# Tensor engine order around the first expert block: warm-up matmuls before the row transposes, the block-expert table placed inside the first up-projection, and the gate sums moved behind block 1's transposes

A Trainium2 kernel in raw Bass, reviewed for correctness before it was run.

## The reference

~~~python
import jax
import jax.numpy as jnp
from jax import lax
import numpy as np
D_MODEL = 1024
BATCH = 1
SEQ = 1024
DEPTH = 1
DEC_BATCH = 1
DEC_SEQ = 512
PAST_LEN = 128
MIX_WIDTH = D_MODEL
POOL_WIDTH = MIX_WIDTH // 2
HG_WIDTH = MIX_WIDTH - POOL_WIDTH
POOL_WINDOWS = (2, 4, 8, 16)
POOL_GROUPS = len(POOL_WINDOWS)
POOL_GROUP_DIM = POOL_WIDTH // POOL_GROUPS
HG_EXPAND = 128
HG_HEADS = HG_WIDTH // HG_EXPAND
HG_DK = HG_EXPAND
HG_DV = HG_WIDTH // HG_HEADS
CHUNK = 16
IN_COLS = POOL_WIDTH + 5 * HG_WIDTH
N_GROUPS = 4
EXPERTS_PER_GROUP = 8
N_EXPERTS = N_GROUPS * EXPERTS_PER_GROUP
TOP_K = 2
D_EXPERT = D_MODEL // 2
EXPERT_BLOCK = 128
EPS = 1e-6
kernel_name = 'hybrid_pool_hgrn2_hiermoe_encoder'
def rmsnorm(x, gain):
    xf = x.astype(jnp.float32)
    y = xf * lax.rsqrt(jnp.mean(xf * xf, axis=-1, keepdims=True) + EPS)
    return (y * gain.astype(jnp.float32)).astype(x.dtype)
def multiscale_pool(u, pool_w, pool_scale):
    B, S, _ = u.shape
    ug = u.astype(jnp.float32).reshape(B, S, POOL_GROUPS, POOL_GROUP_DIM)
    cs = jnp.concatenate([jnp.zeros((B, 1, POOL_GROUPS, POOL_GROUP_DIM), jnp.float32),
                          jnp.cumsum(ug, axis=1)], axis=1)
    t = jnp.arange(S)
    groups = []
    for gi, w in enumerate(POOL_WINDOWS):
        lo = jnp.clip(t - w // 2, 0, S)
        hi = jnp.clip(t + w // 2, 0, S)
        cs_g = cs[:, :, gi]
        window_sum = jnp.take(cs_g, hi, axis=1) - jnp.take(cs_g, lo, axis=1)
        count = (hi - lo).astype(jnp.float32)[None, :, None]
        groups.append(window_sum / count - ug[:, :, gi])
    pooled = jnp.stack(groups, axis=2)
    y = jnp.einsum('bsgc,gcd->bsgd', pooled, pool_w.astype(jnp.float32))
    y = y.reshape(B, S, POOL_WIDTH) * pool_scale.astype(jnp.float32)
    return y.astype(u.dtype)
def chunked_gated_recurrence(q, k, v, log_f):
    B, S, H, DK = q.shape
    DV = v.shape[-1]
    N = S // CHUNK
    def chunks(a):
        return a.reshape(B, N, CHUNK, H, a.shape[-1]).transpose(0, 3, 1, 2, 4)
    q, k, v, log_f = chunks(q), chunks(k), chunks(v), chunks(log_f)
    b = jnp.cumsum(log_f, axis=3)
    b_last = b[:, :, :, -1:, :]
    q_dec = q * jnp.exp(b)
    k_intra = k * jnp.exp(-b)
    k_state = k * jnp.exp(b_last - b)
    chunk_decay = jnp.exp(b_last[:, :, :, 0, :])
    tri_mask = jnp.tril(jnp.ones((CHUNK, CHUNK), dtype=bool))
    scores = jnp.einsum('bhncd,bhnsd->bhncs', q_dec, k_intra)
    scores = jnp.where(tri_mask, scores, 0.0)
    o_intra = jnp.einsum('bhncs,bhnse->bhnce', scores, v)
    def step(state, xs):
        q_c, k_c, v_c, dec_c = xs
        o_c = jnp.einsum('bhcd,bhde->bhce', q_c, state)
        state = dec_c[..., None] * state + jnp.einsum('bhcd,bhce->bhde', k_c, v_c)
        return state, o_c
    xs = (jnp.moveaxis(q_dec, 2, 0), jnp.moveaxis(k_state, 2, 0),
          jnp.moveaxis(v, 2, 0), jnp.moveaxis(chunk_decay, 2, 0))
    _, o_inter = lax.scan(step, jnp.zeros((B, H, DK, DV), jnp.float32), xs)
    o = o_intra + jnp.moveaxis(o_inter, 0, 2)
    return o.transpose(0, 2, 3, 1, 4).reshape(B, S, H, DV)
def hgrn2_mixer(u_q, u_ff, u_fb, u_i, u_g, lb_fwd, lb_bwd, hg_norm_gain):
    B, S, _ = u_q.shape
    def heads(a):
        return a.astype(jnp.float32).reshape(B, S, HG_HEADS, -1)
    q = jax.nn.silu(heads(u_q))
    v = heads(u_i)
    def gate(logit, lb):
        f = lb + (1.0 - lb) * jax.nn.sigmoid(logit.astype(jnp.float32))
        return heads(1.0 - f), heads(jnp.log(f))
    k_f, g_f = gate(u_ff, lb_fwd)
    k_b, g_b = gate(u_fb, lb_bwd)
    o_fwd = chunked_gated_recurrence(q, k_f, v, g_f)
    def rev(a):
        return jnp.flip(a, axis=1)
    o_bwd = rev(chunked_gated_recurrence(rev(q), rev(k_b), rev(v), rev(g_b)))
    o = o_fwd + o_bwd
    o = o * lax.rsqrt(jnp.mean(o * o, axis=-1, keepdims=True) + EPS) * hg_norm_gain.astype(jnp.float32)
    o = o.reshape(B, S, HG_WIDTH) * jax.nn.silu(u_g.astype(jnp.float32))
    return o.astype(u_q.dtype)
def hierarchical_moe(x, router_group_w, router_group_b, router_expert_w, router_expert_b, w1, w3, w2):
    B, S, D = x.shape
    T = B * S
    A = T * TOP_K
    xt = x.reshape(T, D)
    group_logits = (jnp.einsum('td,dg->tg', xt, router_group_w).astype(jnp.float32)
                    + router_group_b.astype(jnp.float32))
    group_prob = jax.nn.softmax(group_logits, axis=-1)
    _, grp = lax.top_k(group_logits, 1)
    grp_prob = jnp.take_along_axis(group_prob, grp, axis=1)
    expert_logits = (jnp.einsum('td,de->te', xt, router_expert_w).astype(jnp.float32)
                     + router_expert_b.astype(jnp.float32)).reshape(T, N_GROUPS, EXPERTS_PER_GROUP)
    in_group = jnp.take_along_axis(expert_logits, grp[:, :, None], axis=1)[:, 0]
    top_val, top_idx = lax.top_k(in_group, TOP_K)
    gate = jax.nn.softmax(top_val, axis=-1) * grp_prob
    expert_id = grp * EXPERTS_PER_GROUP + top_idx
    flat_e = expert_id.reshape(A).astype(jnp.int32)
    order = jnp.argsort(flat_e)
    sorted_e = flat_e[order]
    tok_sorted = (order // TOP_K).astype(jnp.int32)
    gate_sorted = gate.reshape(A)[order]
    counts = jnp.zeros((N_EXPERTS,), jnp.int32).at[flat_e].add(1)
    start = jnp.cumsum(counts) - counts
    padded = (counts + EXPERT_BLOCK - 1) // EXPERT_BLOCK * EXPERT_BLOCK
    pend = jnp.cumsum(padded)
    pstart = pend - padded
    dest = pstart[sorted_e] + jnp.arange(A, dtype=jnp.int32) - start[sorted_e]
    n_blocks = -(-A // EXPERT_BLOCK) + N_EXPERTS
    slot_tok = jnp.full((n_blocks * EXPERT_BLOCK,), T, jnp.int32).at[dest].set(tok_sorted)
    block_expert = jnp.minimum(
        jnp.searchsorted(pend, jnp.arange(n_blocks, dtype=jnp.int32) * EXPERT_BLOCK, side='right'),
        N_EXPERTS - 1)
    x_pad = jnp.concatenate([xt, jnp.zeros((1, D), xt.dtype)], axis=0)
    def expert_block(args):
        toks, e = args
        xb = x_pad[toks]
        h = jax.nn.silu(xb @ w1[e]) * (xb @ w3[e])
        return h @ w2[e]
    y_blocks = lax.map(expert_block, (slot_tok.reshape(n_blocks, EXPERT_BLOCK), block_expert))
    y_sorted = y_blocks.reshape(n_blocks * EXPERT_BLOCK, D)[dest]
    y = jax.ops.segment_sum(y_sorted * gate_sorted[:, None].astype(x.dtype), tok_sorted, num_segments=T)
    return y.reshape(B, S, D).astype(x.dtype)
def layer_lower_bounds(param):
    return jnp.cumsum(jax.nn.softmax(param.astype(jnp.float32), axis=0), axis=0)
def encoder_layer(x, w_in, w_out, pool_w, pool_scale, lb_fwd, lb_bwd, hg_norm_gain, norm_mix, norm_ffn,
                  router_group_w, router_group_b, router_expert_w, router_expert_b, w1, w3, w2):
    n = rmsnorm(x, norm_mix)
    u = jnp.einsum('bsd,de->bse', n, w_in)
    cuts = [POOL_WIDTH + j * HG_WIDTH for j in range(5)]
    u_pool, u_q, u_ff, u_fb, u_i, u_g = jnp.split(u, cuts, axis=-1)
    mix = jnp.concatenate([multiscale_pool(u_pool, pool_w, pool_scale),
                           hgrn2_mixer(u_q, u_ff, u_fb, u_i, u_g, lb_fwd, lb_bwd, hg_norm_gain)], axis=-1)
    x = x + jnp.einsum('bse,ed->bsd', mix, w_out)
    x = x + hierarchical_moe(rmsnorm(x, norm_ffn), router_group_w, router_group_b,
                             router_expert_w, router_expert_b, w1, w3, w2)
    return x
def trunk(x, w_in, w_out, pool_w, pool_scale, hg_lb_fwd, hg_lb_bwd, hg_norm_gain, norm_mix, norm_ffn,
          router_group_w, router_group_b, router_expert_w, router_expert_b,
          expert_w1, expert_w3, expert_w2, norm_final):
    lb_f = layer_lower_bounds(hg_lb_fwd)
    lb_b = layer_lower_bounds(hg_lb_bwd)
    for l in range(DEPTH):
        x = encoder_layer(x, w_in[l], w_out[l], pool_w[l], pool_scale[l], lb_f[l], lb_b[l], hg_norm_gain[l],
                          norm_mix[l], norm_ffn[l], router_group_w[l], router_group_b[l],
                          router_expert_w[l], router_expert_b[l], expert_w1[l], expert_w3[l], expert_w2[l])
    return rmsnorm(x, norm_final)
def setup_inputs(seed: int = 0) -> dict:
    key = jax.random.key(seed)
    ks = jax.random.split(key, 20)
    def nrm(k, shape, scale):
        return jax.random.normal(k, shape, jnp.float32) * scale
    return {
        'x_prompt': nrm(ks[0], (BATCH, SEQ, D_MODEL), 1.0),
        'x_sample': nrm(ks[1], (DEC_BATCH, DEC_SEQ, D_MODEL), 1.0),
        'w_in': nrm(ks[2], (DEPTH, D_MODEL, IN_COLS), D_MODEL ** -0.5),
        'w_out': nrm(ks[3], (DEPTH, MIX_WIDTH, D_MODEL), MIX_WIDTH ** -0.5),
        'pool_w': nrm(ks[4], (DEPTH, POOL_GROUPS, POOL_GROUP_DIM, POOL_GROUP_DIM), POOL_GROUP_DIM ** -0.5),
        'pool_scale': 1.0 + nrm(ks[5], (DEPTH, POOL_WIDTH), 0.02),
        'hg_lb_fwd': nrm(ks[6], (DEPTH + 1, HG_WIDTH), 0.5),
        'hg_lb_bwd': nrm(ks[7], (DEPTH + 1, HG_WIDTH), 0.5),
        'hg_norm_gain': 1.0 + nrm(ks[8], (DEPTH, HG_DV), 0.02),
        'norm_mix': 1.0 + nrm(ks[9], (DEPTH, D_MODEL), 0.02),
        'norm_ffn': 1.0 + nrm(ks[10], (DEPTH, D_MODEL), 0.02),
        'router_group_w': nrm(ks[11], (DEPTH, D_MODEL, N_GROUPS), D_MODEL ** -0.5),
        'router_group_b': nrm(ks[12], (DEPTH, N_GROUPS), 0.01),
        'router_expert_w': nrm(ks[13], (DEPTH, D_MODEL, N_EXPERTS), D_MODEL ** -0.5),
        'router_expert_b': nrm(ks[14], (DEPTH, N_EXPERTS), 0.01),
        'expert_w1': nrm(ks[15], (DEPTH, N_EXPERTS, D_MODEL, D_EXPERT), D_MODEL ** -0.5),
        'expert_w3': nrm(ks[16], (DEPTH, N_EXPERTS, D_MODEL, D_EXPERT), D_MODEL ** -0.5),
        'expert_w2': nrm(ks[17], (DEPTH, N_EXPERTS, D_EXPERT, D_MODEL), D_EXPERT ** -0.5),
        'norm_final': 1.0 + nrm(ks[18], (D_MODEL,), 0.02),
    }
def reference(x_prompt, x_sample, w_in, w_out, pool_w, pool_scale, hg_lb_fwd, hg_lb_bwd, hg_norm_gain,
              norm_mix, norm_ffn, router_group_w, router_group_b, router_expert_w, router_expert_b,
              expert_w1, expert_w3, expert_w2, norm_final):
    y_prompt = trunk(x_prompt, w_in, w_out, pool_w, pool_scale, hg_lb_fwd, hg_lb_bwd, hg_norm_gain,
                     norm_mix, norm_ffn, router_group_w, router_group_b, router_expert_w, router_expert_b,
                     expert_w1, expert_w3, expert_w2, norm_final)
    y_sample = trunk(x_sample, w_in, w_out, pool_w, pool_scale, hg_lb_fwd, hg_lb_bwd, hg_norm_gain,
                     norm_mix, norm_ffn, router_group_w, router_group_b, router_expert_w, router_expert_b,
                     expert_w1, expert_w3, expert_w2, norm_final)
    return (y_prompt, y_sample)
_drawn_inputs = setup_inputs
def setup_inputs(seed=0):
    import zlib
    import numpy as np
    out = dict(_drawn_inputs(seed))
    spreads = {}
    factors = {'pool_scale': 8.324,
     'hg_norm_gain': 11.744,
     'router_group_b': 15.991,
     'router_expert_b': 16.537,
     'norm_final': 8.404,
     'norm_ffn': 3.816}
    for name, (base, spread) in spreads.items():
        noise = np.random.default_rng([zlib.crc32(name.encode()), seed]).standard_normal(out[name].shape)
        drawn = base * np.exp(spread * noise) if base else spread * noise
        out[name] = jnp.asarray(drawn.astype(out[name].dtype))
    for name, factor in factors.items():
        out[name] = (out[name] * factor).astype(out[name].dtype)
    return out
~~~

## The kernel before

This version passed the check below.

Parts that the change does not touch are left out, as marked.

~~~python
import concourse.bass as bass
from concourse import mybir
from contextlib import ExitStack
P = 128
D = 1024
KT = D // P
T_PROMPT, T_SAMPLE = 1024, 512
T = T_PROMPT + T_SAMPLE
NT = T // P
GT = 512
NG = T // GT
BG = GT // P
HEADS = 4
SUB = 32
NSUB = P // SUB
WIDTH = 512
Q, FF, FB, OG, VAL = range(5)
SECTION_COLUMN = [1 * WIDTH, 2 * WIDTH, 3 * WIDTH, 5 * WIDTH, 4 * WIDTH]
SECTIONS = len(SECTION_COLUMN)
UNITS = SECTIONS * NG
POOLS = 4
POOL_UNITS = POOLS * NG
WINDOWS = (2, 4, 8, 16)
PAD = 8
POOL_W = T + 4 * PAD
XCH = 4
XK = KT // XCH
PARTS_OF_POOL = ((0, T_PROMPT), (T_PROMPT + 2 * PAD, T_SAMPLE))
EPS = 1e-6
FWD, BWD = 0, 1
STEPS = [(BWD, 2), (BWD, 1), (BWD, 0), (FWD, 0), (FWD, 1), (FWD, 2)]
NEW_SEQUENCE = {(BWD, 2), (BWD, 1), (FWD, 0), (FWD, 2)}
NS = len(STEPS)
BEFORE, PER_STEP = 3, 2
assert BEFORE + NS * PER_STEP == UNITS
W_LOADS = [(), (0,), (), (1,), (2,), (3, 4)]
PK = POOLS + HEADS - 2
HALF = 512
PARTS = 2 * NT
PARTS_FIRST, PARTS_OF_STEP = 3, (4, 4, 4, 4, 3, 2)
assert PARTS_FIRST + sum(PARTS_OF_STEP) == PARTS
def parts_of_step(n):
    first = PARTS_FIRST + sum(PARTS_OF_STEP[:n])
    return range(first, first + PARTS_OF_STEP[n])
N_GROUPS, PER_GROUP = 4, 8
NE = N_GROUPS * PER_GROUP
NLOG = N_GROUPS + NE
FE = 512
FT = FE // P
SURE = 0
CAPACITY = ((0, 128), (5, 112), (15, 104), (23, 96))
FEWER = 8
SOONER, LATER = slice(0, NT - 4), slice(NT - 4, NT)
MAIN_BLOCKS = NE
FIXED = MAIN_BLOCKS - 2
SIX = 6
LEAST, LESS = CAPACITY[-1][1] + 1, CAPACITY[-2][1] + 1
LATE = min(NE - 1, 2 * T // LEAST) - (CAPACITY[-1][0] - 1)
MAX_OVER = -(-(LATE + (2 * T - LATE * LEAST) // LESS) // SIX) * SIX
BIG, MORE = (1, 2), 32
BIG_BLOCKS = len(BIG)
MORE_ROWS = BIG_BLOCKS * MORE
ROWS = P + MORE
MORE_COLUMN = MAIN_BLOCKS + MAX_OVER + 2
BLOCK_COLUMNS = MORE_COLUMN + BIG_BLOCKS
def is_big(b):
    return isinstance(b, int) and b in BIG
def capacity(b):
    return planned(b) if isinstance(b, int) and b < FIXED else P
def planned(b):
    r = b if b < 2 else (NE - b // 2 if b % 2 else b // 2 + 1)
    return [rows for first, rows in CAPACITY if first <= r][-1]
HOT_BY = ("pool", "act", "pool", "dve", "act", "pool", "act", "dve")
def hot_by(c, engine):
    return HOT_BY[c % len(HOT_BY)] == engine
C_MIX, C_SCALE, C_GAIN, C_LB = 0, KT, KT + POOLS, KT + POOLS + 1
C_N = C_LB + 4 * HEADS
R_FFN, R_FINAL, R_BIAS = 0, D, 2 * D
R_N = 2 * D + NLOG
def pool_column(t):
    return PAD + t + (2 * PAD if t >= T_PROMPT else 0)
def static(i, value):
    return isinstance(i, int) and i == value
def trunk_program(nc, x_all, x_t, w_in, w_out, pool_w, cols, rows, edge_weights, router_w,
                  w1, w3, w2, out):
    f32, i32, u32 = mybir.dt.float32, mybir.dt.int32, mybir.dt.uint32
    ALU, ACT, AX = mybir.AluOpType, mybir.ActivationFunctionType, mybir.AxisListType
    ds = bass.ds
    def scratch(name, shape, dt=f32):
        return nc.dram_tensor(name, shape, dt, kind="Internal").ap()
    u_dram = scratch("u_dram", (HEADS * SECTIONS * P, T))
    mix_dram = scratch("mix_dram", (KT * P, T))
    part_dram = scratch("part_dram", (T, D))
    x1_dram = scratch("x1_dram", (T + P, D))
    xn_dram = scratch("xn_dram", (T + P, D))
    always, mixing = ExitStack(), ExitStack()
    def sb(stack, name, shape, dt=f32):
        return stack.enter_context(nc.sbuf_tensor(name, shape, dt))
    with always:
        def sem(name):
            return always.enter_context(nc.semaphore(name))
        bank = [always.enter_context(nc.psum_tensor(f"bank{i}", [P, 512], f32)) for i in range(8)]
        ident = sb(always, "ident", [P, P])
        ones = sb(always, "ones", [P, P])
        colc = sb(always, "colc", [P, C_N])
        eps_col = sb(always, "eps_col", [P, 1])
        ss = sb(always, "ss", [P, 2])
        rstd = sb(always, "rstd", [P, 2])
        wide = sb(always, "wide", [P, KT * T])
        mid = sb(always, "mid", [P, SECTIONS * KT * P])
        early = sb(always, "early", [P, 4 * POOL_W])
        class Region:
            def __init__(self, tensor):
                self.tensor, self.at = tensor, 0
            def take(self, *dims):
                n = 1
                for d in dims:
                    n *= d
# ... lines 119 to 150 left out
        region = Region(early)
        hot = region.take(2 * NT, P)
        hotb = region.take(2 * NT, BLOCK_COLUMNS)
        hotg = region.take(2 * NT, BLOCK_COLUMNS)
# ... lines 155 to 164 left out
        LW = NSUB * (P + SUB)
# ... lines 166 to 196 left out
        wup = sb(experts, "wup", [P, 2, 2, KT, FE])
        w1t, w3t = wup[:, :, 0, :, :], wup[:, :, 1, :, :]
        final = wup[:, :, :, :, :].rearrange("p s w k n -> p (s w k n)")[:, 0:NT * D].rearrange(
            "p (t d) -> p t d", d=D)
# ... lines 201 to 237 left out
        bcmp = sb(blockwise, "bcmp", [P, NE])
        bsum = sb(blockwise, "bsum", [P, 1])
        where = sb(blockwise, "where", [P, 2, NT])
        whole = sb(blockwise, "whole", [P, 3, 2 * NT], i32)
# ... lines 242 to 252 left out
        BANKED = (FT - 1) * ROWS
# ... lines 254 to 270 left out
        x0_loaded = [sem(f"x0_loaded{c}") for c in range(XCH)]
        x_loaded = [None] + [sem(f"x_loaded{g}") for g in range(1, NG)]
        wgain0_ready = sem("wgain0_ready")
        wgain_ready = sem("wgain_ready")
# ... lines 275 to 339 left out
        picks_ready = sem("picks_ready")
        tables_summed = sem("tables_summed")
        parts_ready = sem("parts_ready")
        hot_ready = sem("hot_ready")
# ... lines 344 to 348 left out
        sure_known = sem("sure_known")
        bexp_ready = sem("bexp_ready")
        blocks_known = sem("blocks_known")
        routed = sem("routed")
# ... lines 353 to 361 left out
        ymore_added = sem("ymore_added")
        w1_loaded = [sem(f"w1_loaded{s}") for s in range(2)]
        w3_loaded = [sem(f"w3_loaded{s}") for s in range(2)]
        w2_loaded = [sem(f"w2_loaded{s}") for s in range(2)]
        xgT_ready = sem("xgT_ready")
        xgT_copied = sem("xgT_copied")
        h1_ready = sem("h1_ready")
        h3_ready = sem("h3_ready")
        sil_ready = sem("sil_ready")
        hid_ready = sem("hid_ready")
        y_ready = sem("y_ready")
# ... lines 373 to 391 left out
        COUNTS, SURE_TOKENS, BLOCK_EXPERTS, TOKENS, GATES = range(1, 6)
        PROJ = bank[0:3]
        TK, TV, KV, SC, OUT = bank[3:8]
        XSUM = bank[7]
        MS = TV
        FIRST_CONSTS, CONSTS = 4, 10
# ... lines 398 to 400 left out
        class Chain:
            def __init__(self, eng, s):
                self.eng, self.sem, self.base, self.n, self.off, self.per = eng, s, 0, 0, None, 0
            def value(self):
                return self.base + self.n if self.off is None else self.off * self.per + (self.base + self.n)
            def link(self, ins):
                ins.then_inc(self.sem, 1)
# ... lines 408 to 414 left out
            def leave(self, iterations):
                assert self.n == self.per, (self.n, self.per)
                self.base, self.n, self.off = self.base + self.per * iterations, 0, None
        def heads_loop(eng, chain, body):
            chain.start()
# ... lines 420 to 443 left out
        def blocks_loop(eng, first, used, body):
            if first % 2:
                body(first, first % 2, capacity(first), capacity(first + 1))
                first += 1
            ends = [b for b in range(first + 2, FIXED - 2, 2)
                    if (capacity(b), capacity(b + 1)) != (capacity(b - 2), capacity(b - 1))]
            ends += [FIXED - 2, FIXED]
            for start, end in zip([first] + ends[:-1], ends):
# ... lines 452 to 462 left out
        FIRST_BEHIND = NT // 3 * 2 - 1
        SECOND_BEHIND = FIRST_BEHIND + 2
        POOL_TILE = FIRST_BEHIND - 1
        TILES_SOONER = 0
        SUMMED_AT = FIRST_BEHIND
        ROOT_ORDER = list(range(NT))
        ROOT_ORDER.insert(FIRST_BEHIND + 1, NT)
        ROOT_ORDER.insert(SECOND_BEHIND + 2, NT + 1)
        LAST_ROWS = planned(FIXED)
# ... lines 472 to 474 left out
        def _(sp):
# ... lines 476 to 575 left out
            sp.dma_start(w1t[:, 0, :, :].rearrange("p k n -> p (k n)"), w1[SURE * P:(SURE + 1) * P, :]
                         ).then_inc(w1_loaded[0], 16)
            sp.dma_start(w3t[:, 0, :, :].rearrange("p k n -> p (k n)"), w3[SURE * P:(SURE + 1) * P, :]
                         ).then_inc(w3_loaded[0], 16)
# ... lines 580 to 589 left out
            def load_expert(b, s, rows=P, coming=P):
                first = static(b, 1)
                e = sp.value_load(expert_of[0:1, ds(b, 1)], min_val=0, max_val=NE - 1)
                if not first:
                    sp.wait_ge(h1_ready, b - 1)
                sp.dma_start(w1t[:, s, :, :].rearrange("p k n -> p (k n)"), w1[ds(e * P, P), :]
                             ).then_inc(w1_loaded[s], 16)
                if not first:
                    sp.wait_ge(h3_ready, b - 1)
# ... lines 599 to 616 left out
            for i in range(NT // 2):
                if i < 2:
                    sp.wait_ge(h1_ready, used - 1)
                elif i < NT // 3:
                    sp.wait_ge(h3_ready, used - 1)
                else:
                    sp.wait_ge(h1_ready, used)
                sp.dma_start(final[:, 2 * i:2 * i + 2, :], x1_dram[2 * i * P:(2 * i + 2) * P, :].rearrange(
                    "(t p) d -> p t d", p=P)).then_inc(final_loaded[i if i < 2 else i // 2 + 1], 16)
# ... lines 626 to 632 left out
        def _(pool):
# ... lines 634 to 831 left out
            for i, (rows, x, t) in enumerate(((P, final[:, POOL_TILE, :], POOL_TILE),
                                              (LAST_ROWS, xg[0:LAST_ROWS, 0, :], NT))):
                pool.wait_ge(first_rstd_ready, i + 1)
                pool.tensor_scalar(x, x, fss[0:rows, 2, t:t + 1], None, ALU.mult).then_inc(first_scaled, 1)
                pool.wait_ge(first_scaled, 2 * i + 1)
                pool.tensor_tensor(x, x, rowc[0:rows, R_FINAL:R_FINAL + D], ALU.mult).then_inc(first_scaled, 1)
# ... lines 838 to 843 left out
            for s in range(2):
# ... lines 845 to 847 left out
                pool.indirect_dma_start(out=out[:, :],
                                        out_offset=bass.IndirectOffsetOnAxis(ap=sidx[0:LAST_ROWS, s:s + 1], axis=0),
                                        in_=xg[0:LAST_ROWS, s, :], in_offset=None).then_inc(last_stored, 16)
        @block.scalar
        def _(act):
# ... lines 853 to 964 left out
            chain.start()
            def square_sum(done, count, x, junk, signal):
                act.wait_ge(done, count)
                chain.link(act.activation(junk, x, ACT.Square, accum_out=ss[:, 0:1]))
                act.activation(ss[:, 1:2], ss[:, 0:1], ACT.Sqrt, bias=eps_col[:, 0:1],
# ... lines 970 to 1014 left out
            def expert_block(b, s, rows=P, coming=P, last=False):
                act.wait_ge(h1_ready, b + 1)
                ge(act, hid_ready, b)
                if is_big(b):
                    act.activation(sil_all[:, 0:BANKED], bank[2][:, 0:BANKED], ACT.Silu)
                    act.activation(sil_all[:, BANKED:], bank[4][:, 0:ROWS], ACT.Silu).then_inc(sil_ready, 1)
                else:
                    act.activation(sil, bank[2][:, :], ACT.Silu).then_inc(sil_ready, 1)
                if not last and not static(b, 0):
                    copy_xgT(b + 1)
# ... lines 1025 to 1057 left out
        def _(dve):
# ... lines 1059 to 1292 left out
            chain.start()
            def residual(t, s, between=None, meanwhile=None):
                dve.wait_ge(xres_loaded[s], t * 8 + (16 - 8 * s))
                if not (isinstance(t, int) and t < 2):
# ... lines 1297 to 1319 left out
            FAR = 1.0e30
# ... lines 1321 to 1389 left out
            link(dve.memset(sure_slot[:, :], 1.0))
            dve.wait_ge(tables_summed, COUNTS)
            link(dve.tensor_tensor_scan(sure_upto[:, :], sure_slot[:, :], bank[1][:, SURE * NT:(SURE + 1) * NT], 0.0,
                                        ALU.mult, ALU.add))
# ... lines 1394 to 1406 left out
            link(dve.tensor_tensor_scan(upto[:, :, :].rearrange("p e t -> p (e t)"),
                                        first_tile[:, :, :].rearrange("p e t -> p (e t)"),
                                        bank[1][:, 0:NT * NE], 0.0, ALU.mult, ALU.add))
            dve.wait_ge(tables_summed, SURE_TOKENS)
            link(dve.tensor_scalar(sure_free[:, :], bank[6][:, 0:1], 0.0, row_id[:, 0:1], ALU.is_equal, ALU.mult))
            link(dve.scalar_tensor_tensor(out=sure_free[:, :], in0=bank[6][:, 0:1], scalar=float(T),
# ... lines 1413 to 1463 left out
            link(dve.tensor_reduce(bsum[:, 0:1], bcmp[:, 0:NE], axis=AX.X, op=ALU.add))
            dve.tensor_scalar(bsum[:, 0:1], bsum[:, 0:1], float(NE - 1), None, ALU.min).then_inc(bexp_ready, 1)
            link(dve.tensor_tensor(bend[:, :], bend[:, :], bcount[:, :], ALU.subtract))
            link(dve.tensor_tensor(to_over[:, :], main_slot[:, :], cap[:, :], ALU.add))
# ... lines 1468 to 1482 left out
            link(dve.tensor_tensor(slots[:, :, :], slots[:, :, :], masked[:, :, :], ALU.add))
            dve.wait_ge(tables_summed, BLOCK_EXPERTS)
            dve.tensor_copy(expert_of[0:1, :], bank[5][0:1, 0:nb]).then_inc(blocks_known, 1)
            for j in range(2):
                link(dve.tensor_tensor(masked[:, :, :], pick[j][:, :, :], slots[:, :, :], ALU.mult))
# ... lines 1488 to 1494 left out
            for c in range(2 * NT):
                t = c % NT
                if hot_by(c, "dve"):
                    dve.tensor_scalar(hot[:, c, :], lane[:, :], parts[:, 1, c:c + 1], None, ALU.is_equal)
                dve.tensor_scalar(hotb[:, c, :], lane[:, 0:nb], parts[:, 0, c:c + 1],
                                  token_id[:, t:t + 1], ALU.is_equal, ALU.mult).then_inc(hot_ready, 1)
            def next_rows(b, s):
# ... lines 1502 to 1504 left out
            def hidden(b, s):
                dve.wait_ge(sil_ready, b + 1)
                dve.wait_ge(h3_ready, b + 1)
                ge(dve, y_ready, 2 * b - 2)
# ... lines 1509 to 1516 left out
            def copy_y(b, s):
                if not (isinstance(b, int) and b < 2):
                    dve.wait_ge(y_added[s], b * 8 - 8 * s)
                dve.tensor_copy(sidx[:, s:s + 1], token_of[:, ds(b, 1)])
                for half in range(2):
                    dve.wait_ge(y_ready, 2 * b + (half + 1))
                    dve.tensor_scalar(yst[:, s, half * 512:(half + 1) * 512], bank[5 + half][:, :],
                                      gate_of[:, ds(b, 1)], None, ALU.mult).then_inc(y_copied, 1)
            def copy_more():
                for half, source in enumerate((bank[7], bank[4])):
                    dve.wait_ge(ymore_ready, half + 1)
                    dve.tensor_scalar(ymore[0:MORE_ROWS, half * 512:(half + 1) * 512], source[0:MORE_ROWS, :],
                                      gate_more[0:MORE_ROWS, :], None,
                                      ALU.mult).then_inc(ymore_copied, 1)
            hidden(0, 0)
            dve.wait_ge(tables_summed, TOKENS)
            link(dve.tensor_scalar(slot_free[:, :], bank[1][:, 0:nb], 0.0, row_id[:, 0:1], ALU.is_equal, ALU.mult))
            link(dve.scalar_tensor_tensor(out=slot_free[:, :], in0=bank[1][:, 0:nb], scalar=float(T),
                                          in1=slot_free[:, :], op0=ALU.add, op1=ALU.add))
            dve.tensor_copy(token_of[:, :], slot_free[:, :]).then_inc(routed, 1)
# ... lines 1537 to 1539 left out
            for c in range(2 * NT):
                j, t = divmod(c, NT)
                dve.tensor_scalar(hotg[:, c, :], lane[:, 0:nb], parts[:, 0, c:c + 1],
                                  gate[:, t, j:j + 1], ALU.is_equal, ALU.mult).then_inc(hotg_ready, 1)
            next_rows(2, 0)
            used = dve.value_load(blocks_over[0:1, 0:1], min_val=0, max_val=MAX_OVER) + MAIN_BLOCKS
            dve.wait_ge(tables_summed, GATES)
            link(dve.tensor_copy(gate_of[:, :], bank[7][:, 0:nb]))
            dve.tensor_tensor(gate_more[:, :], gate_of[:, MORE_COLUMN:MORE_COLUMN + 1],
                              gate_of[:, MORE_COLUMN + 1:MORE_COLUMN + 2], ALU.add).then_inc(gates_known, 1)
# ... lines 1550 to 1560 left out
            copy_y(used - 3, 1)
            dve.tensor_scalar(last_ids[:, :], ident[:, :], slot_free[:, ds(used - 1, 1)], None,
                              ALU.mult).then_inc(last_ids_ready, 1)
            hidden(used - 2, 0)
# ... lines 1565 to 1576 left out
            def first_of_last():
                copy_y(used - 2, 0)
                dve.wait_ge(last_ids_spread, 1)
                first = slot_free[:, ds(used - 2, 1)]
                link(dve.tensor_scalar(same_token[:, :], bank[7][:, 0:P], first, None, ALU.is_equal))
                link(dve.tensor_reduce(twice[:, 0:1], same_token[:, 0:LAST_ROWS], axis=AX.X, op=ALU.add))
                link(dve.scalar_tensor_tensor(out=twice[:, 0:1], in0=first, scalar=float(T), in1=twice[:, 0:1],
# ... lines 1584 to 1616 left out
        def _(pe):
# ... lines 1618 to 1624 left out
            def pool_unit(g, c):
# ... lines 1626 to 1629 left out
                for k in range(KT):
                    if c == 0 and k % XK == 0:
                        wait_x(pe, g, k // XK)
                    last = pe.matmul(PROJ[j % 3][:, :], wsec[:, c, k, :], nT[:, k, g * GT:(g + 1) * GT],
                                     start=(k == 0), stop=(k == KT - 1))
                last.then_inc(gemm_done, 1)
            def mean_squares(g):
                pe.wait_ge(sum_ready, g + 1)
                ge(pe, rstd_ready, g)
                pe.matmul(XSUM[:, :], ones[:, :], square_sum[:, :], start=True, stop=True).then_inc(meansq_ready, 1)
            def bank_for_unit(h, u):
                sec, g = divmod(u, NG)
                if g == 0:
                    pe.wait_ge(w_loaded[sec], h * 16 + (32 if sec < POOLS else 16))
                if static(h, 0) and sec == 0:
                    pe.wait_ge(nT_ready, KT * (g + 1))
                if u >= 3:
# ... lines 1647 to 1656 left out
            def pool_map(c):
# ... lines 1658 to 1660 left out
                for g in range(NG):
                    ge(pe, pmix_ready, (c - 1) * NG + g + 1)
                    c0 = pool_column(g * GT)
                    pe.matmul(bank[3 + g][:, :], wpool[:, c, :], ptok[c][:, c0:c0 + GT],
                              start=True, stop=True).then_inc(py_ready, 1)
            for g in range(NG):
                for c in range(POOLS):
                    pool_unit(g, c)
                    if g == 0 and c in (0, POOLS - 1):
                        mean_squares(c and 1)
                    if g == 1 and c == 0:
                        mean_squares(2)
                    if g == NG - 1 and c > 1:
                        pool_map(c - 2)
            for u in range(UNITS):
# ... lines 1676 to 1678 left out
            def to_tokens(h, n):
# ... lines 1680 to 1683 left out
                if d == BWD:
                    ge(pe, rr_ready, h * NG)
                    pe.wait_ge(v_loaded[n], h * 16 + 16)
                    for b in range(BG):
                        pe.transpose(TV[:, b * P:(b + 1) * P], rin[:, n % 2, 2, b * P:(b + 1) * P], ident[:, :])
                for b in range(BG):
                    last = pe.transpose(TK[:, b * P:(b + 1) * P], kst[:, b * P:(b + 1) * P], ident[:, :])
                last.then_inc(kT_ready, 1)
            def scores(h, n):
# ... lines 1693 to 1695 left out
                for away in range(NSUB):
                    for b in range(BG):
                        for i in range(NSUB):
# ... lines 1699 to 1702 left out
                            last = pe.matmul(SC[k0:k0 + SUB, c0:c0 + SUB], lev[d][:, b, j * P + k0:j * P + k0 + SUB],
                                             qs[:, c0:c0 + SUB], start=True, stop=True, tile_position=(0, k0))
                last.then_inc(sc_ready, 1)
            def updates(h, n):
# ... lines 1707 to 1709 left out
                for b in range(BG):
                    last = pe.matmul(KV[:, b * P:(b + 1) * P], ktok[:, b, :], vtok[:, g * BG + b, :],
                                     start=True, stop=True)
                last.then_inc(kv_ready, 1)
            def block_outputs(h, n):
# ... lines 1715 to 1724 left out
                for b in range(BG):
                    cs = slice(b * P, (b + 1) * P)
                    if d == FWD:
                        pe.matmul(OUT[:, cs], vtok[:, g * BG + b, :], scsum[:, b, :], start=True, stop=False)
                    last = pe.matmul(OUT[:, cs], state[:, b if d == FWD else b + 1, :], qint[:, cs],
                                     start=(d == BWD), stop=True)
                last.then_inc(o_ready, 1)
            def mean_square(h, g):
# ... lines 1733 to 1735 left out
                ge(pe, rr_ready, h * NG + g)
                pe.matmul(MS[:, :], ones[:, :], osq[:, :], start=True, stop=True).then_inc(ms_ready, 1)
            def bank_for_part(v):
                t = v // 2
# ... lines 1740 to 1759 left out
            def recurrence(h):
# ... lines 1761 to 1776 left out
                for n, (d, g) in enumerate(STEPS):
# ... lines 1778 to 1790 left out
                    else:
                        part_of_tile(v, 2, 4)
                    if d == FWD and g > 0:
                        mean_square(h, g - 1)
                    if more:
# ... lines 1796 to 1807 left out
            def project_half(t, s, half):
                if half == 0:
                    pe.wait_ge(mixt_loaded[s], t * 8 + (16 - 8 * s))
                if not (isinstance(t, int) and t < 2):
                    pe.wait_ge(x1_ready, 2 * t - 3 + half)
                for k in range(PK, KT):
# ... lines 1814 to 1816 left out
            def transpose_tile(t, s):
# ... lines 1818 to 1820 left out
                for half in range(2):
                    ge(pe, xnT_copied, 2 * t + (half - 1))
                    for k in range(KT // 2):
                        c0 = (half * KT // 2 + k) * P
                        last = pe.transpose(bank[4 + half][:, k * P:(k + 1) * P], xnt[:, s, c0:c0 + P], ident[:, :])
                    last.then_inc(xnT_ready, 1)
            def by_column_tile(target, n, stationary, moving, first, final):
                for c0 in range(0, P, SUB):
                    last = pe.matmul(target[c0:c0 + SUB, 0:n], stationary[:, c0:c0 + SUB], moving,
                                     start=first, stop=final, tile_position=(0, c0))
                return last
            def route_tile(t):
                pe.wait_ge(xnT_copied, 2 * t + 2)
                ge(pe, logits_ready, t)
                for k in range(KT):
                    last = by_column_tile(bank[6], NLOG, xnT[:, k, :], rw[:, k, :], k == 0, k == KT - 1)
                last.then_inc(router_ready, 1)
            project_half(0, 0, 0)
            mean_square(HEADS - 1, NG - 1)
            project_half(0, 0, 1)
            project_half(1, 1, 0)
            project_half(1, 1, 1)
            for t in range(2, 4):
                project_half(t, t % 2, 0)
                transpose_tile(t - 2, t % 2)
                project_half(t, t % 2, 1)
                route_tile(t - 2)
            with pe.Fori(2, NT // 2) as i:
                for s in range(2):
                    project_half(2 * i + s, s, 0)
                    transpose_tile(2 * i + (s - 2), s)
                    project_half(2 * i + s, s, 1)
                    route_tile(2 * i + (s - 2))
            for s in range(2):
                transpose_tile(NT - 2 + s, s)
                route_tile(NT - 2 + s)
            for i, ts in enumerate((SOONER, LATER)):
                pe.wait_ge(picks_ready, i + 1)
                pe.matmul(bank[0][:, ts.start * NE:ts.stop * NE], before[:, :],
                          work[:, ts, :].rearrange("p t e -> p (t e)"), start=True, stop=True)
                last = pe.matmul(bank[1][:, 0:NT * NE].rearrange("p (e t) -> p e t", t=NT)[:, :, ts], ones[:, :],
                                 work[:, ts, :].rearrange("p t e -> p e t"), start=True, stop=True)
            last.then_inc(tables_summed, 1)
            for t in range(NT):
                pe.wait_ge(sure_hot_ready, t // (NT // 2) + 1)
                last = by_column_tile(bank[6], 1, hot[:, t, :], sure_ids[:, t:t + 1], t == 0, t == NT - 1)
            last.then_inc(tables_summed, 1)
            nb = BLOCK_COLUMNS
            def transpose_rows(b, s, rows=P):
                pe.wait_ge(xg_loaded[s], b * 8 + (16 - 8 * s))
                for half in range(2):
                    ge(pe, xgT_copied, 2 * b + (half - 1))
                    for k in range(KT // 2):
                        c0 = (half * KT // 2 + k) * P
                        last = pe.transpose(rows_bank(b, half)[:, k * P:k * P + rows], xg[0:rows, s, c0:c0 + P],
                                            ident[0:rows, 0:rows])
                    last.then_inc(xgT_ready, 1)
            def up(b, s, rows, weights, loaded, out_bank, free, done):
                big = is_big(b)
                if big:
                    rows = ROWS
                    pe.wait_ge(xmoreT_copied, BIG.index(b) + 1)
                pe.wait_ge(loaded[s], b * 8 + (16 - 8 * s))
                ge(pe, free, b)
                for f in range(FT):
                    target, at = bank[out_bank], f * rows if big else f * P
                    if big and f == FT - 1:
                        target, at = bank[4 if out_bank == 2 else 7], 0
                        if out_bank == 3:
                            pe.wait_ge(gates_known, 1)
                    for k in range(KT):
                        wide_tile = P // 2 if rows < P else P
                        for c0 in range(0, P, wide_tile):
                            last = pe.matmul(target[c0:c0 + wide_tile, at:at + rows],
                                             weights[:, s, k, f * P + c0:f * P + c0 + wide_tile], xgT[:, k, 0:rows],
                                             start=(k == 0), stop=(k == KT - 1), tile_position=(0, c0))
                last.then_inc(done, 1)
            def first_up(b, s, rows):
                pe.wait_ge(xgT_copied, 2 * b + 2)
                up(b, s, rows, w1t, w1_loaded, 2, sil_ready, h1_ready)
            def second_up(b, s, rows):
                up(b, s, rows, w3t, w3_loaded, 3, hid_ready, h3_ready)
            def down(b, s, targets=None):
                pe.wait_ge(w2_loaded[s], b * 8 + (16 - 8 * s))
                pe.wait_ge(hid_ready, b + 1)
                for half, target in enumerate(targets or (bank[5], bank[6])):
                    if not targets:
                        ge(pe, y_copied, 2 * b + (half - 1))
                    for k in range(FT):
                        last = pe.matmul(target[:, :],
                                         hid_big[s][:, k, 0:P] if is_big(b) else hidT[s][:, k, :],
                                         w2t[:, s, k, half * 512:(half + 1) * 512],
                                         start=(k == 0), stop=(k == FT - 1))
                    last.then_inc(y_ready, 1)
            transpose_rows(0, 0)
            first_up(0, 0, capacity(0))
            pe.wait_ge(bexp_ready, 1)
            pe.matmul(bank[5][0:1, 0:nb], bsum[:, 0:1], ident[:, 0:nb], start=True, stop=True).then_inc(tables_summed, 1)
            second_up(0, 0, capacity(0))
            for c in range(2 * NT):
                pe.wait_ge(hot_ready, c + 1)
                if hot_by(c, "pool"):
                    pe.wait_ge(hotrow_ready, sum(hot_by(b, "pool") for b in range(c + 1)))
                if hot_by(c, "act"):
                    pe.wait_ge(hotact_ready, sum(hot_by(b, "act") for b in range(c + 1)))
                last = by_column_tile(bank[1], nb, hot[:, c, :], hotb[:, c, :], c == 0, c == 2 * NT - 1)
            last.then_inc(tables_summed, 1)
            def sum_gates(c0, c1):
                for c in range(c0, c1):
                    pe.wait_ge(hotg_ready, c + 1)
                    last = by_column_tile(bank[7], nb, hot[:, c, :], hotg[:, c, :], c == 0, c == 2 * NT - 1)
                if c1 == 2 * NT:
                    last.then_inc(tables_summed, 1)
            pe.wait_ge(blocks_known, 1)
            down(0, 0)
            sum_gates(0, 2 * NT)
            pe.wait_ge(routed, 1)
            used = pe.value_load(blocks_over[0:1, 0:1], min_val=0, max_val=MAX_OVER) + MAIN_BLOCKS
            def transpose_more():
                pe.wait_ge(xmore_loaded, 16)
                for k in range(KT):
                    last = pe.transpose(bank[4][:, k * MORE_ROWS:(k + 1) * MORE_ROWS],
                                        xmore[0:MORE_ROWS, k * P:(k + 1) * P], ident[0:MORE_ROWS, 0:MORE_ROWS])
                last.then_inc(xmoreT_ready, 1)
            def down_more():
                for b in BIG:
                    pe.wait_ge(w2_loaded[b % 2], b // 2 * 16 + 16)
                pe.wait_ge(hid_ready, BIG[-1] + 1)
                for half, target in enumerate((bank[7], bank[4])):
                    for k in range(FT):
                        for i, b in enumerate(BIG):
                            s, c0 = b % 2, i * MORE
                            last = pe.matmul(target[c0:c0 + MORE, :], hid_big[s][:, k, P:ROWS],
                                             w2t[:, s, k, half * 512:(half + 1) * 512],
                                             start=(k == 0), stop=(k == FT - 1), tile_position=(0, c0))
                    last.then_inc(ymore_ready, 1)
            transpose_rows(1, 1)
            transpose_more()
            first_up(1, 1, capacity(1))
            second_up(1, 1, capacity(1))
            transpose_rows(2, 0)
            def expert_step(b, s, rows=P, coming=P):
                first_up(b, s, rows)
                second_up(b, s, rows)
                transpose_rows(b + 1, 1 - s, coming)
                down(b - 1, 1 - s)
            expert_step(2, 0, coming=capacity(3))
            down_more()
            blocks_loop(pe, 3, used, expert_step)
            down(used - 3, 1)
            first_up(used - 2, 0, LAST_ROWS)
            second_up(used - 2, 0, LAST_ROWS)
            transpose_rows(used - 1, 1)
            pe.wait_ge(last_ids_ready, 1)
            pe.matmul(bank[7][:, 0:P], ones[:, :], last_ids[:, :], start=True, stop=True).then_inc(last_ids_spread, 1)
            down(used - 2, 0)
            first_up(used - 1, 1, LAST_ROWS)
            second_up(used - 1, 1, LAST_ROWS)
            pe.wait_ge(first_rows_known, 1)
            down(used - 1, 1, (bank[4], bank[7]))
            pe.wait_ge(first_rows_known, 1)
            for half in range(2):
                pe.wait_ge(y_copied, 2 * used - 3 + half)
                pe.matmul(bank[2 + half][0:LAST_ROWS, :], same_token[0:LAST_ROWS, 0:LAST_ROWS],
                          yst[0:LAST_ROWS, 0, half * 512:(half + 1) * 512], start=True, stop=True).then_inc(both_ready, 1)
def kernel(**inputs):
    import numpy as np
    import concourse.bacc as bacc
    from concourse.bass_utils import run_bass_kernel_spmd as run
    nc = bacc.Bacc("TRN2", target_bir_lowering=False, num_devices=1)
    f32 = mybir.dt.float32
    a = {k: np.ascontiguousarray(v) for k, v in inputs.items()}
    cols = np.concatenate([a["norm_mix"].reshape(KT, P).T, a["pool_scale"].reshape(POOLS, P).T,
                           a["hg_norm_gain"].reshape(1, P).T,
                           a["hg_lb_fwd"].reshape(2 * HEADS, P).T, a["hg_lb_bwd"].reshape(2 * HEADS, P).T], axis=1)
    rows = np.concatenate([a["norm_ffn"].reshape(-1), a["norm_final"].reshape(-1),
                           a["router_group_b"].reshape(-1), a["router_expert_b"].reshape(-1)])
    edge = np.ones((POOLS, 2, PAD), np.float32)
    for c, w in enumerate(WINDOWS):
        t = np.arange(PAD)
        edge[c, 0] = w / (np.float32(1) * (t + w // 2 - np.clip(t - w // 2, 0, None)))
        edge[c, 1] = w / (np.float32(1) * (np.clip(t - PAD + w // 2, None, 0) - (t - PAD - w // 2)))
    x = np.concatenate([a["x_prompt"].reshape(-1, D), a["x_sample"].reshape(-1, D)])
    def by_partition(w, parts):
# ... lines 2005 to 2015 left out
    args = [nc.dram_tensor(k, v.shape, f32, kind="ExternalInput").ap() for k, v in arrays.items()]
    out = nc.dram_tensor("y", (T + 2 * P, D), f32, kind="ExternalOutput").ap()
# ... lines 2018 to 2021 left out
~~~

## The change

The change keeps the tensor engine busy through the routing phase. It runs five throwaway matmuls on one-hot data already on chip, so that the array's clock is up when the first expert block starts. It issues the small matmul that turns the block-expert column after the first quarter of block 0's up-projection, so the vector engine gets that table sooner. It also moves the gate sums behind the transposes of block 1 and of the extra rows, so those transposes do not wait for the gate one-hots.

~~~diff
--- before.py
+++ after.py
@@ -69,8 +69,9 @@
     return planned(b) if isinstance(b, int) and b < FIXED else P
 def planned(b):
     r = b if b < 2 else (NE - b // 2 if b % 2 else b // 2 + 1)
     return [rows for first, rows in CAPACITY if first <= r][-1]
+WARM = 5
 HOT_BY = ("pool", "act", "pool", "dve", "act", "pool", "act", "dve")
 def hot_by(c, engine):
     return HOT_BY[c % len(HOT_BY)] == engine
 C_MIX, C_SCALE, C_GAIN, C_LB = 0, KT, KT + POOLS, KT + POOLS + 1
@@ -1865,8 +1866,9 @@
                 pe.wait_ge(sure_hot_ready, t // (NT // 2) + 1)
                 last = by_column_tile(bank[6], 1, hot[:, t, :], sure_ids[:, t:t + 1], t == 0, t == NT - 1)
             last.then_inc(tables_summed, 1)
             nb = BLOCK_COLUMNS
+            squares_like = hot[:, 0:4, :].rearrange("p t c -> p (t c)")
             def transpose_rows(b, s, rows=P):
                 pe.wait_ge(xg_loaded[s], b * 8 + (16 - 8 * s))
                 for half in range(2):
                     ge(pe, xgT_copied, 2 * b + (half - 1))
@@ -1874,16 +1876,18 @@
                         c0 = (half * KT // 2 + k) * P
                         last = pe.transpose(rows_bank(b, half)[:, k * P:k * P + rows], xg[0:rows, s, c0:c0 + P],
                                             ident[0:rows, 0:rows])
                     last.then_inc(xgT_ready, 1)
-            def up(b, s, rows, weights, loaded, out_bank, free, done):
+            def up(b, s, rows, weights, loaded, out_bank, free, done, between=None):
                 big = is_big(b)
                 if big:
                     rows = ROWS
                     pe.wait_ge(xmoreT_copied, BIG.index(b) + 1)
                 pe.wait_ge(loaded[s], b * 8 + (16 - 8 * s))
                 ge(pe, free, b)
                 for f in range(FT):
+                    if f == 1 and between:
+                        between()
                     target, at = bank[out_bank], f * rows if big else f * P
                     if big and f == FT - 1:
                         target, at = bank[4 if out_bank == 2 else 7], 0
                         if out_bank == 3:
@@ -1894,11 +1898,11 @@
                             last = pe.matmul(target[c0:c0 + wide_tile, at:at + rows],
                                              weights[:, s, k, f * P + c0:f * P + c0 + wide_tile], xgT[:, k, 0:rows],
                                              start=(k == 0), stop=(k == KT - 1), tile_position=(0, c0))
                 last.then_inc(done, 1)
-            def first_up(b, s, rows):
+            def first_up(b, s, rows, between=None):
                 pe.wait_ge(xgT_copied, 2 * b + 2)
-                up(b, s, rows, w1t, w1_loaded, 2, sil_ready, h1_ready)
+                up(b, s, rows, w1t, w1_loaded, 2, sil_ready, h1_ready, between)
             def second_up(b, s, rows):
                 up(b, s, rows, w3t, w3_loaded, 3, hid_ready, h3_ready)
             def down(b, s, targets=None):
                 pe.wait_ge(w2_loaded[s], b * 8 + (16 - 8 * s))
@@ -1911,12 +1915,16 @@
                                          hid_big[s][:, k, 0:P] if is_big(b) else hidT[s][:, k, :],
                                          w2t[:, s, k, half * 512:(half + 1) * 512],
                                          start=(k == 0), stop=(k == FT - 1))
                     last.then_inc(y_ready, 1)
+            for _ in range(WARM):
+                pe.matmul(bank[5][:, :], ident[:, :], squares_like, start=True, stop=True)
             transpose_rows(0, 0)
-            first_up(0, 0, capacity(0))
-            pe.wait_ge(bexp_ready, 1)
-            pe.matmul(bank[5][0:1, 0:nb], bsum[:, 0:1], ident[:, 0:nb], start=True, stop=True).then_inc(tables_summed, 1)
+            def turn_experts():
+                pe.wait_ge(bexp_ready, 1)
+                pe.matmul(bank[5][0:1, 0:nb], bsum[:, 0:1], ident[:, 0:nb], start=True, stop=True
+                          ).then_inc(tables_summed, 1)
+            first_up(0, 0, capacity(0), between=turn_experts)
             second_up(0, 0, capacity(0))
             for c in range(2 * NT):
                 pe.wait_ge(hot_ready, c + 1)
                 if hot_by(c, "pool"):
@@ -1932,9 +1940,8 @@
                 if c1 == 2 * NT:
                     last.then_inc(tables_summed, 1)
             pe.wait_ge(blocks_known, 1)
             down(0, 0)
-            sum_gates(0, 2 * NT)
             pe.wait_ge(routed, 1)
             used = pe.value_load(blocks_over[0:1, 0:1], min_val=0, max_val=MAX_OVER) + MAIN_BLOCKS
             def transpose_more():
                 pe.wait_ge(xmore_loaded, 16)
@@ -1955,8 +1962,9 @@
                                              start=(k == 0), stop=(k == FT - 1), tile_position=(0, c0))
                     last.then_inc(ymore_ready, 1)
             transpose_rows(1, 1)
             transpose_more()
+            sum_gates(0, 2 * NT)
             first_up(1, 1, capacity(1))
             second_up(1, 1, capacity(1))
             transpose_rows(2, 0)
             def expert_step(b, s, rows=P, coming=P):
~~~

## The check

The check is the build for the chip, then a run in the instruction-level simulator with its race detector on. The run must end, and the outputs must be finite and agree with the reference within bounds. The ways it can end:

A. it passes
B. a data race: two accesses to the same memory (SBUF, PSUM or DRAM) that nothing orders, a PSUM bank conflict among them
C. a semaphore race: a wait that different increments can meet, or an increment or clear that is not ordered with a wait and can change what the wait sees
D. deadlock or hang: instructions wait on each other for ever, whether the build finds the cycle, the simulator stops, or the run times out
E. NaN or inf turns up in an output or on the way
F. wrong values: finite, but they differ from the reference by more than the check allows
G. a read of memory that was never written or still holds another tile's data, or an access out of bounds
H. the build refuses the kernel: no space, an operand or instruction that the hardware rules do not allow, or a check of the builder such as low-precision accumulation
I. the chip stops the program with an error

## The review, before the run

**Warm-up matmuls, operand `hot[:, 0:4, :]`.** This is the riskiest new access.
- Initialisation: tiles 0 to 3 were read just before as stationary operands under `pe.wait_ge(sure_hot_ready, t // (NT // 2) + 1)`. All 128 columns were covered, so they are written and finite.
- Shape: 4 × 128 contiguous floats give a 512-column moving operand, which is one bank.
- Overwrite: the next writers are pool (c = 0, 2), act (c = 1) and dve (c = 3). `tables_summed` = SURE_TOKENS no longer covers these late reads. The writers need `parts`, which dve derives from `pick[j]*slots` after `dve.wait_ge(tables_summed, BLOCK_EXPERTS)`. PE raises that third count in `turn_experts`, behind the warm matmuls. Pool and act must get `parts` from that dve chain, so all three are ordered.

**Warm-up output, bank 5.**
- Its last earlier users were the odd halves of `transpose_tile`. `route_tile(NT-1)` waits `xnT_copied >= 2*NT`, so the last copy out is finished.
- The later `turn_experts` matmul uses `start=True`, so the junk is overwritten.
- dve reads only `bank[5][0:1, 0:nb]`, after count 3.
- `down(0, 0)` still waits `blocks_known` before it reuses bank 5.

**`turn_experts` inside `up`.**
- It runs at f = 1, when the f = 0 group in bank 2 is already stopped, and it writes a different bank. No open accumulation is cleared.
- The positional arguments line up: `between` is last. Only the `first_up(0, 0, ...)` call passes it, so the loop bodies are unchanged.
- PE now waits for `bexp_ready` before `h1_ready` reaches 1. In dve's program `bexp_ready` precedes `hidden(0, 0)`, so dve does not need block 0's result for it. A cycle would need act or sp to owe dve something after its wait for `h1_ready` at 1. Nothing shown suggests that.

**Semaphore counts.** `tables_summed` still rises COUNTS 1, SURE_TOKENS 2, BLOCK_EXPERTS 3, TOKENS 4, GATES 5, all from PE in program order. No increment was added or lost.

**Moved `sum_gates`.**
- It needs `hotg_ready` = 24. dve makes these after `routed`, in a loop with no visible wait on PE, and waits for GATES only afterwards.
- PE now first needs `xg_loaded[1] >= 16`, `xgT_copied >= 1` then `2`, and `xmore_loaded >= 16`.
- The block 0 copies are already done. The gathers need token ids, which come from the TOKENS table, not from gates.
- If pool issued the extra-row gather only after `gates_known`, or after scattering block 0, PE and dve would wait on each other. Those pool lines are not shown, and this place deserves the least trust. The data dependence does not require such an order.

**Banks around the move.**
- Bank 7 is written by `sum_gates` and read by dve after GATES. PE writes it again in `second_up(1, 1)`, behind `pe.wait_ge(gates_known, 1)`.
- Block 1's transposes cannot use bank 7: in the passing version they followed `sum_gates` with no wait on the gate copy.
- `transpose_more` uses bank 4, which `sum_gates` does not touch.
- Bank 1 may be reused because both dve reads of it come before `routed`, and PE still waits `routed`.

**Lifetime of `hot` and `hotg`.**
- With 66 block columns the three tables take 3072 + 2 × 1584 = 6240 of `early`'s 6272 floats.
- They are now read later. An alias overwritten on `xgT_ready` or `xmoreT_ready` would race, but none is visible.
- h1 for block 1 still follows `sum_gates`, as does everything dve does after GATES.

**`value_load(blocks_over)`.** It now rests on the waits up to `routed`, no longer on `hotg_ready` as well. `routed` sits directly before it, as its intended guard.

**Numerics.** The same sums are formed in the same order within each table.

Chances: A 83, B 5, C 1, D 7, E 1, F 1, G 1, H 1, I 0.

Forecast: A

## The result

The version passed the check. It also gave the right result on a Trainium2 chip.

## Which parts matter

Each of these was run through the same check:

- the change without its part at lines 1915 to 1918 (from `transpose_rows(0, 0)`) of the kernel before: passed the check

## Why

Three things move on the tensor engine. The full version passed the check and also gave the right result on a Trainium2 chip. It also passed with lines 1915 to 1918 left as before. That run has no warm-up matmuls and the old place of the block-expert matmul, but it keeps the later `sum_gates`. So that later place passes the check with or without the rest. The rest without the later place was not run.

**Warm-up reads.** `squares_like` is `hot[:, 0:4, :]`, 4 × 128 = 512 columns, one bank's width in fp32. The loop just above waited `pe.wait_ge(sure_hot_ready, t // (NT // 2) + 1)` up to 2 and read all twelve tiles, so the data is written. `hot` is next rewritten from `parts`, which the vector engine forms after `dve.wait_ge(tables_summed, BLOCK_EXPERTS)`. The tensor engine raises that count in `turn_experts`, after the warm-up matmuls, and by the Trainium skill's page on TensorE matmuls finish in program order. Issued before the `sure_hot_ready` waits, the same matmuls would have had nothing ordering them after the writers.

**Warm-up writes.** Bank 5 last served `transpose_tile`. `route_tile(NT - 1)` waits `xnT_copied` at 2 × 11 + 2 = 24, which is every copy out. The junk disappears because the next matmul whose result is read there uses `start=True`. Without that flag the expert table could have been added onto junk.

**Block-expert matmul.** It now runs at f = 1 of `first_up(0, 0, ...)`. The f = 0 sums in bank 2 are closed and its own target is bank 5, so no sum is disturbed. In the vector engine's order `bexp_ready` comes before the wait for BLOCK_EXPERTS, and both come before `hidden(0, 0)`. So, in the lines shown, `bexp_ready` needs no result of block 0's up-projection, and the run ended. Placed after `pe.wait_ge(blocks_known, 1)`, the matmul would never have been reached: the vector engine raises `blocks_known`, and the `hot_ready` that the tensor engine waits for even earlier, only after that table is summed.

**Counts.** `tables_summed` still rises COUNTS, SURE_TOKENS, BLOCK_EXPERTS, TOKENS, GATES, one each, all from the tensor engine in program order.

**Gate sums.** The vector engine makes the 24 `hotg` tiles after `routed` and waits for GATES only later. The tensor engine reaches `sum_gates` after `transpose_rows(1, 1)`, which needs `xgT_copied` at 1 and 2 (block 0's copies, already waited for in `first_up(0, ...)`), and `xg_loaded[1]`, and after `transpose_more`, which needs `xmore_loaded`. It still precedes `second_up(1, 1, ...)`, whose last quarter waits `gates_known`. Two calls further down, behind `second_up`, the tensor engine would have waited for `gates_known` while the vector engine waited for GATES, for ever. That same wait keeps bank 7 from being overwritten before the gates are read.

**`blocks_over`.** The `value_load` is no longer behind the `hotg_ready` waits; the last wait before it is `pe.wait_ge(routed, 1)`. In the vector engine's order `routed` comes before the `hotg` tiles, so the old waits inside `sum_gates` guarded more than it did. The write of `blocks_over` is in a part left out; the passing runs are the evidence that it is ordered before this load.

**Not settled.** The lines that issue the gathers, choose `rows_bank` and order the other writers of `hot` are left out; the two passing runs stand in for them. Whether five matmuls raise the clock in time is shown by no run.

## On a chip

This version was run on a Trainium2 chip and the result was right; a right result there does not by itself show that every access is ordered. A simulator pass leaves the purpose of the warm-up open: the Trainium skill's page on TensorE says the clock rises after about 3.4 µs of activity in a free-running window, and no timing is shown.

## The review in hindsight

The forecast was right. The deciding steps were placing `bexp_ready` before `hidden(0, 0)` in the vector engine's order, and seeing that GATES is awaited only after the `hotg` tiles are made, while `sum_gates` still precedes the `gates_known` wait in `second_up(1, 1, ...)`. The review named the left-out gather lines as the least trusted place. The run that kept only the later `sum_gates` passed, which closes that doubt.

One step was weaker than it was written: "Block 1's transposes cannot use bank 7: in the passing version they followed `sum_gates` with no wait on the gate copy." They do wait for `xg_loaded[1]`, and the gather behind it is left out, so an indirect order through `gates_known` was not excluded. The sentence should have been marked as likely. The passing runs, with the race detector on, now cover it.

## What to carry to other kernels

When work moves within one engine's program, list the semaphores it raises and find in each other engine's program the first wait on them that needs the moved work's own count. To avoid a hang, the work must stay before the first wait on this engine that depends on that other engine going on past that wait. Check too that the waits the work carries with it do not depend on anything that now comes behind it. For throwaway matmuls, check that the operand is already written, that its next writer is ordered behind the increment on a later matmul of the same engine, that the bank has been read out, and that the next matmul whose result is read there starts with `start=True`.
